# Slot release of the weight-chunk stream: the chunk-used semaphore replaced by completion counts on the matmuls of each phase

A Trainium2 kernel in raw Bass, reviewed for correctness before it was run.

## The reference

~~~python
import jax, jax.numpy as jnp
from jax import lax
import numpy as np
D_MODEL = 1024
BATCH = 1
SEQ = 256
DEPTH = 2
A_HEADS = 8
A_HEAD_DIM = 64
A_LATENT = 128
IDX_HEADS = 8
IDX_DIM = 32
TOPK_MAX = 256
Q_BLOCK = 128
R_HEADS = 4
R_DK = 128
R_DV = 128
R_CHUNK = 128
CONV_WIDTH = 31
P_HEADS = 8
P_NKEYS = 128
P_EXPERTS = P_NKEYS * P_NKEYS
P_QDIM = 256
P_TOPK = 16
P_TOKEN_BLOCK = 128
EPS = 1e-6
IN_SIZES = (A_HEADS * A_HEAD_DIM,
            A_LATENT,
            IDX_HEADS * IDX_DIM,
            IDX_DIM,
            IDX_HEADS,
            R_HEADS * R_DK,
            R_HEADS * R_DK,
            R_HEADS * R_DV,
            R_HEADS * R_DV)
W_IN_COLS = sum(IN_SIZES)
MIX_WIDTH = A_HEADS * A_HEAD_DIM + R_HEADS * R_DV
kernel_name = 'hybrid_dsa_retention_conformer_peer'
def rms_norm(x, g):
    xf = x.astype(jnp.float32)
    y = xf * lax.rsqrt(jnp.mean(xf * xf, axis=-1, keepdims=True) + EPS)
    return (y * g.astype(jnp.float32)).astype(x.dtype)
def layer_norm(x, g, b):
    xf = x.astype(jnp.float32)
    mu = jnp.mean(xf, axis=-1, keepdims=True)
    var = jnp.mean(jnp.square(xf - mu), axis=-1, keepdims=True)
    y = (xf - mu) * lax.rsqrt(var + EPS)
    return (y * g.astype(jnp.float32) + b.astype(jnp.float32)).astype(x.dtype)
def dsa_sparse_attention(q_a, c_kv, q_idx, k_idx, w_idx, w_uk, w_uv):
    B, L, _ = q_a.shape
    topk = min(TOPK_MAX, L // 4)
    n_blk = L // Q_BLOCK
    q_a = q_a.reshape(B, L, A_HEADS, A_HEAD_DIM)
    q_lat = jnp.einsum('bshd,hcd->bshc', q_a, w_uk)
    q_idx = q_idx.reshape(B, L, IDX_HEADS, IDX_DIM)
    w_idx = w_idx * (IDX_HEADS ** -0.5)
    to_blocks = lambda t: t.reshape((B, n_blk, Q_BLOCK) + t.shape[2:]).swapaxes(0, 1)
    key_pos = jnp.arange(L)
    scale = A_HEAD_DIM ** -0.5
    def block(args):
        ql, qi, wi, blk = args
        q_pos = blk * Q_BLOCK + jnp.arange(Q_BLOCK)
        rel = jax.nn.relu(jnp.einsum('bqhd,bsd->bqhs', qi, k_idx))
        score = jnp.einsum('bqhs,bqh->bqs', rel, wi)
        causal = key_pos[None, :] <= q_pos[:, None]
        score = jnp.where(causal[None], score, -jnp.inf)
        _, idx = lax.top_k(score, topk)
        valid = idx <= q_pos[None, :, None]
        c_sel = jax.vmap(lambda c, i: c[i])(c_kv, idx)
        logits = jnp.einsum('bqhc,bqkc->bqhk', ql, c_sel).astype(jnp.float32) * scale
        logits = jnp.where(valid[:, :, None, :], logits, -jnp.inf)
        p = jax.nn.softmax(logits, axis=-1).astype(c_sel.dtype)
        return jnp.einsum('bqhk,bqkc->bqhc', p, c_sel)
    o_lat = lax.map(block, (to_blocks(q_lat), to_blocks(q_idx), to_blocks(w_idx),
                            jnp.arange(n_blk)))
    o_lat = o_lat.swapaxes(0, 1).reshape(B, L, A_HEADS, A_LATENT)
    out = jnp.einsum('bshc,hcd->bshd', o_lat, w_uv)
    return out.reshape(B, L, A_HEADS * A_HEAD_DIM)
def rotary(x):
    L, d = x.shape[1], x.shape[-1]
    inv_freq = 1.0 / (10000.0 ** jnp.linspace(0.0, 1.0, d // 2, dtype=jnp.float32))
    ang = jnp.arange(L, dtype=jnp.float32)[:, None] * inv_freq[None, :]
    cos = jnp.cos(ang)[None, :, None, :]
    sin = jnp.sin(ang)[None, :, None, :]
    x1 = x[..., 0::2]
    x2 = x[..., 1::2]
    return jnp.stack([x1 * cos - x2 * sin, x1 * sin + x2 * cos], axis=-1).reshape(x.shape)
def chunkwise_retention(q, k, v):
    B, L, _ = q.shape
    C = R_CHUNK
    N = L // C
    f32 = jnp.float32
    q = rotary(q.astype(f32).reshape(B, L, R_HEADS, R_DK))
    k = rotary(k.astype(f32).reshape(B, L, R_HEADS, R_DK)) * (R_DK ** -0.5)
    v = v.astype(f32).reshape(B, L, R_HEADS, R_DV)
    log_g = jnp.log1p(-jnp.exp2(-5.0 - jnp.arange(R_HEADS, dtype=f32)))
    pos = jnp.arange(C, dtype=f32)
    diff = pos[:, None] - pos[None, :]
    decay = jnp.where(diff >= 0, jnp.exp(jnp.maximum(diff, 0.0)[None] * log_g[:, None, None]), 0.0)
    xi = jnp.exp((pos + 1.0)[None, :] * log_g[:, None])
    zeta = jnp.exp((C - 1.0 - pos)[None, :] * log_g[:, None])
    g_chunk = jnp.exp(C * log_g)
    chunks = lambda t: t.reshape(B, N, C, R_HEADS, t.shape[-1]).transpose(1, 0, 3, 2, 4)
    qc, kc, vc = chunks(q), chunks(k), chunks(v)
    inner = jnp.einsum('nbhce,nbhse->nbhcs', qc, kc) * decay
    inner = jnp.einsum('nbhcs,nbhse->nbhce', inner, vc)
    def step(state, inp):
        qn, kn, vn = inp
        cross = jnp.einsum('bhcd,bhde->bhce', qn, state) * xi[None, :, :, None]
        state = state * g_chunk[None, :, None, None] + jnp.einsum(
            'bhcd,bhce->bhde', kn * zeta[None, :, :, None], vn)
        return state, cross
    state0 = jnp.zeros((B, R_HEADS, R_DK, R_DV), f32)
    _, cross = lax.scan(step, state0, (qc, kc, vc))
    out = (inner + cross).transpose(1, 0, 3, 2, 4).reshape(B, L, R_HEADS, R_DV)
    mu = jnp.mean(out, axis=-1, keepdims=True)
    var = jnp.mean(jnp.square(out - mu), axis=-1, keepdims=True)
    return (out - mu) * lax.rsqrt(var + EPS)
def attention_retention_mixer(h, w_in, kv_norm, w_uk, w_uv, w_o):
    B, L, _ = h.shape
    proj = h @ w_in
    points = np.cumsum(IN_SIZES)[:-1].tolist()
    qa, ckv, qi, ki, wi, rq, rk, rv, rg = jnp.split(proj, points, axis=-1)
    ckv = rms_norm(ckv, kv_norm)
    a_out = dsa_sparse_attention(qa, ckv, qi, ki, wi, w_uk, w_uv)
    ret = chunkwise_retention(rq, rk, rv).reshape(B, L, R_HEADS * R_DV).astype(h.dtype)
    b_out = jax.nn.silu(rg) * ret
    return jnp.concatenate([a_out, b_out], axis=-1) @ w_o
def conformer_conv_module(h, w_pw1, b_pw1, w_dw, b_dw, ln_g, ln_b, w_pw2, b_pw2):
    D = h.shape[-1]
    a = h @ w_pw1 + b_pw1
    a = a[..., :D] * jax.nn.sigmoid(a[..., D:])
    y = lax.conv_general_dilated(a, w_dw[:, None, :], window_strides=(1,),
                                 padding=((CONV_WIDTH - 1, 0),),
                                 dimension_numbers=('NWC', 'WIO', 'NWC'),
                                 feature_group_count=D) + b_dw
    y = jax.nn.silu(layer_norm(y, ln_g, ln_b))
    return y @ w_pw2 + b_pw2
def peer_ffn(h, w_q, sub_keys, u, v):
    B, L, D = h.shape
    T = B * L
    xf = h.reshape(T, D)
    q = (xf @ w_q).reshape(T, P_HEADS, 2, P_QDIM // 2)
    s1 = jnp.einsum('thd,kd->thk', q[:, :, 0], sub_keys[0])
    s2 = jnp.einsum('thd,kd->thk', q[:, :, 1], sub_keys[1])
    v1, i1 = lax.top_k(s1, P_TOPK)
    v2, i2 = lax.top_k(s2, P_TOPK)
    cand = (v1[..., :, None] + v2[..., None, :]).reshape(T, P_HEADS, P_TOPK * P_TOPK)
    sv, ci = lax.top_k(cand, P_TOPK)
    e1 = jnp.take_along_axis(i1, ci // P_TOPK, axis=-1)
    e2 = jnp.take_along_axis(i2, ci % P_TOPK, axis=-1)
    eidx = (e1 * P_NKEYS + e2).reshape(T, P_HEADS * P_TOPK)
    gate = jax.nn.softmax(sv.astype(jnp.float32), axis=-1).astype(h.dtype).reshape(T, P_HEADS * P_TOPK)
    n_blk = T // P_TOKEN_BLOCK
    def block(args):
        xb, ib, gb = args
        hb = jnp.einsum('td,tkd->tk', xb, u[ib])
        act = jax.nn.gelu(hb, approximate=False) * gb
        return jnp.einsum('tk,tkd->td', act, v[ib])
    out = lax.map(block, (xf.reshape(n_blk, P_TOKEN_BLOCK, D),
                          eidx.reshape(n_blk, P_TOKEN_BLOCK, -1),
                          gate.reshape(n_blk, P_TOKEN_BLOCK, -1)))
    return out.reshape(B, L, D)
def setup_inputs(seed: int = 0) -> dict:
    key = jax.random.key(seed)
    ks = iter(jax.random.split(key, 32))
    n_even = (DEPTH + 1) // 2
    n_odd = DEPTH // 2
    D = D_MODEL
    def nrm(shape, scale):
        return jax.random.normal(next(ks), shape, jnp.float32) * scale
    def gain(shape):
        return 1.0 + nrm(shape, 0.01)
    return {
        'x': nrm((BATCH, SEQ, D), 1.0),
        'mix_norm_e': gain((n_even, D)),
        'w_in': nrm((n_even, D, W_IN_COLS), D ** -0.5),
        'kv_norm': gain((n_even, A_LATENT)),
        'w_uk': nrm((n_even, A_HEADS, A_LATENT, A_HEAD_DIM), A_HEAD_DIM ** -0.5),
        'w_uv': nrm((n_even, A_HEADS, A_LATENT, A_HEAD_DIM), A_LATENT ** -0.5),
        'w_o': nrm((n_even, MIX_WIDTH, D), MIX_WIDTH ** -0.5),
        'mix_norm_o': gain((n_odd, D)),
        'conv_w1': nrm((n_odd, D, 2 * D), D ** -0.5),
        'conv_b1': nrm((n_odd, 2 * D), 0.01),
        'conv_dw': nrm((n_odd, CONV_WIDTH, D), CONV_WIDTH ** -0.5),
        'conv_dw_b': nrm((n_odd, D), 0.01),
        'conv_ln_g': gain((n_odd, D)),
        'conv_ln_b': nrm((n_odd, D), 0.01),
        'conv_w2': nrm((n_odd, D, D), D ** -0.5),
        'conv_b2': nrm((n_odd, D), 0.01),
        'ffn_norm': gain((DEPTH, D)),
        'peer_wq': nrm((DEPTH, D, P_HEADS * P_QDIM), D ** -0.5),
        'peer_keys': nrm((DEPTH, 2, P_NKEYS, P_QDIM // 2), (P_QDIM // 2) ** -0.5),
        'peer_u': nrm((DEPTH, P_EXPERTS, D), D ** -0.5),
        'peer_v': nrm((DEPTH, P_EXPERTS, D), D ** -0.5),
        'final_norm': gain((D,)),
    }
def reference(x, mix_norm_e, w_in, kv_norm, w_uk, w_uv, w_o, mix_norm_o, conv_w1, conv_b1,
              conv_dw, conv_dw_b, conv_ln_g, conv_ln_b, conv_w2, conv_b2, ffn_norm,
              peer_wq, peer_keys, peer_u, peer_v, final_norm):
    for layer in range(DEPTH):
        j = layer // 2
        if layer % 2 == 0:
            h = rms_norm(x, mix_norm_e[j])
            x = x + attention_retention_mixer(h, w_in[j], kv_norm[j], w_uk[j], w_uv[j], w_o[j])
        else:
            h = rms_norm(x, mix_norm_o[j])
            x = x + conformer_conv_module(h, conv_w1[j], conv_b1[j], conv_dw[j], conv_dw_b[j],
                                          conv_ln_g[j], conv_ln_b[j], conv_w2[j], conv_b2[j])
        h = rms_norm(x, ffn_norm[layer])
        x = x + peer_ffn(h, peer_wq[layer], peer_keys[layer], peer_u[layer], peer_v[layer])
    return rms_norm(x, final_norm)
_drawn_inputs = setup_inputs
def setup_inputs(seed=0):
    import zlib
    import numpy as np
    out = dict(_drawn_inputs(seed))
    spreads = {}
    factors = {'kv_norm': 8.0,
     'mix_norm_o': 8.0,
     'conv_b1': 8.0,
     'conv_dw_b': 5.412,
     'conv_ln_g': 8.0,
     'conv_ln_b': 8.0,
     'conv_b2': 7.175,
     'ffn_norm': 8.0,
     'peer_wq': 3.087,
     'peer_keys': 3.084,
     'peer_u': 3.387,
     'peer_v': 3.053,
     'final_norm': 5.512}
    for name, (base, spread) in spreads.items():
        noise = np.random.default_rng([zlib.crc32(name.encode()), seed]).standard_normal(out[name].shape)
        drawn = base * np.exp(spread * noise) if base else spread * noise
        out[name] = __import__('jax').numpy.asarray(drawn.astype(out[name].dtype))
    for name, factor in factors.items():
        out[name] = (out[name] * factor).astype(out[name].dtype)
    return out
~~~

## The kernel before

This version failed with a data race:

~~~text
RaceCondition: Single-core race (core 0)
WRITE(stream) without proper synchronization with prior op READ(stream) which is PE instruction #501, but this WRITE is only synchronized with PE instructions through #500. The current op is SDMA packets on HWDGE queue of SP (qSPDynamicHW) engines 0,1,2,3,4,5,6,7,8,9,10,11,12,13,14,15 (#21 on engine 0).
Prior Instruction I-4377 :  PE Matmult wait:S[chunk_loaded0]>=16 out=[dt.float32@pm_set:[[2048, 128], [1, 256]]] in=[dt.float32@stream_set:[[8192, 128], [1, 256]], dt.float32@mixbuf_set:[[2048, 128], [1, 128]]] start_tensor_calc=True stop_tensor_calc=False tile_size=(128, 128) tile_position=(0, 0) 
Current Instruction I-80 :  SP DMACopy wait:S[chunk_used]>=1 out=[dt.float32@stream_set:[[8192, 128], [1, 2048]]] in=[dt.float32@wq_dram_set:[[2048, 128], [1, 2048]]] queue=qSPDynamicHW mode=Copy oob_is_err=True cce_op=AluOpType.bypass single_packet=False ant_dge_precooked=True  update:S[chunk_loaded0]+=16
~~~

Parts that the change does not touch are left out, as marked.

~~~python
import concourse.bass as bass
from concourse import mybir
from contextlib import ExitStack
import numpy as np
P = 128
D = 1024
KD = D // P
TILES = 2
SEQ = TILES * P
LAYERS = 2
A_HEADS, A_DIM, LATENT = 8, 64, 128
I_HEADS, I_DIM = 8, 32
TOPK = SEQ // 4
R_HEADS, R_D = 4, 128
TAPS = 31
HIST = TAPS - 1
P_HEADS, P_TOP = 8, 16
PICKS = P_HEADS * P_TOP
EPS = 1e-6
C_QA = 0
C_CKV = C_QA + A_HEADS * A_DIM
C_QI = C_CKV + LATENT
C_KI = C_QI + I_HEADS * I_DIM
C_WI = C_KI + I_DIM
C_RQ = C_WI + I_HEADS
C_RK = C_RQ + R_HEADS * R_D
C_RV = C_RK + R_HEADS * R_D
C_RG = C_RV + R_HEADS * R_D
C_END = C_RG + R_HEADS * R_D
W_PARTS = [(C_CKV, C_RQ), (C_QA, C_CKV), (C_RQ, C_RK), (C_RK, C_RV), (C_RV, C_RG), (C_RG, C_END)]
TOKENS = TILES * P
WCOLS = 256
CHUNK = KD * WCOLS
SLOTS = 4
E2_CHUNK = CHUNK // D
E_CHUNKS = P // E2_CHUNK
E2_HALF = P // 2
GROUP = 8
GROUPS = TOKENS // GROUP
BIG = P * TOKENS
MASKED = -(2.0 ** 126)
TAKEN = -(2.0 ** 127)
OFF = -1e30
LOWEST = -3e38
NORM_TILE = [0, 1] * 5
FIN = 8
C_WO = 0
C_WQ = [4, 4 + P_HEADS + 2 * E_CHUNKS + KD + 4]
C_U = [c + P_HEADS for c in C_WQ]
C_V = [c + E_CHUNKS for c in C_U]
C_W1 = C_V[0] + E_CHUNKS
C_W2 = C_W1 + KD
CP_DW, CP_BA, CP_BG, CP_DWB, CP_G, CP_B = 0, KD * TAPS, KD * TAPS + KD, KD * TAPS + 2 * KD, KD * TAPS + 3 * KD, KD * TAPS + 4 * KD
CP_NORM = CP_B + KD
CP = CP_NORM + 4 * KD
def hybrid_decoder_trunk_kernel(nc, x, w_in, kv_norm, uk_t, uv_w, w_o, rot, decay,
                                w1, chan, w2, b2, final_gain, wq, keys_t, u0, u1, v0, v1, out):
    f32, u32 = mybir.dt.float32, mybir.dt.uint32
    ALU, ACT, AX = mybir.AluOpType, mybir.ActivationFunctionType, mybir.AxisListType
# ... lines 60 to 62 left out
    with ctx:
        def sb(name, shape, dt=f32):
            return ctx.enter_context(nc.sbuf_tensor(name, shape, dt))
        def sem(name):
            return ctx.enter_context(nc.semaphore(name))
        big = sb("big", [P, BIG])
        stream = sb("stream", [P, SLOTS, CHUNK])
        x_tok = sb("x_tok", [P, TILES, D])
        h_tok = sb("h_tok", [P, TILES, D])
# ... lines 72 to 88 left out
        best_ab = sb("best_ab", [P, 2, 2, P_TOP], u32)
        gate_sum = sb("gate_sum", [P, TILES * P_HEADS])
        ss = sb("ss", [P, len(NORM_TILE)])
        root = sb("root", [P, len(NORM_TILE)])
# ... lines 93 to 101 left out
        def in_big(*dims):
# ... lines 103 to 106 left out
            sizes = {names[i]: dims[i] for i in range(len(dims) - 1)}
            return v if len(dims) == 1 else v.rearrange(f"p ({' '.join(names)}) -> p {' '.join(names)}", **sizes)
        glu = in_big(KD, HIST + TOKENS)
        y_t = in_big(KD, TOKENS)
# ... lines 111 to 169 left out
        side = ctx.enter_context(nc.psum_tensor("side", [P, 4, 512], f32))
        side_flat = side[:, :, :].rearrange("p b c -> p (b c)")
        pm = ctx.enter_context(nc.psum_tensor("pm", [P, 4 * 512], f32))
        x_loaded = [sem(f"x_loaded{t}") for t in range(TILES)]
        w_in_loaded = [sem(f"w_in_loaded{i}") for i in range(len(W_PARTS))]
        rot_loaded, uk_loaded, small_loaded, decay_loaded = sem("rot_loaded"), sem("uk_loaded"), sem("small_loaded"), sem("decay_loaded")
        const_ready = sem("const_ready")
        row_loaded = sem("row_loaded")
        norm_root, h_ready, h_t_ps, h_t_ready = sem("norm_root"), sem("h_ready"), sem("h_t_ps"), sem("h_t_ready")
        x_ready = sem("x_ready")
        bias_added = sem("bias_added")
        proj_ps = sem("proj_ps")
        proj_read = [sem(f"proj_read{b}") for b in range(4)]
        ckv_root, c_ready = sem("ckv_root"), sem("c_ready")
        idx_ps, rel_ready, score_ready, causal_ready = sem("idx_ps"), sem("rel_ready"), sem("score_ready"), sem("causal_ready")
        taken_ready, mask_ready = sem("taken_ready"), sem("mask_ready")
        rot_ready = sem("rot_ready")
        ki_copied = sem("ki_copied")
        rg_sig = sem("rg_sig")
        ret_s_ps, ret_s_ready, ret_ps = sem("ret_s_ps"), sem("ret_s_ready"), sem("ret_ps")
        gn_var, gn_rooted, b_ready, b_t_ps, b_t_ready = sem("gn_var"), sem("gn_rooted"), sem("b_ready"), sem("b_t_ps"), sem("b_t_ready")
        ql_ps, ql_ready = sem("ql_ps"), sem("ql_ready")
        logit_ps, logit_ready, expo_ready, prob_ready = sem("logit_ps"), sem("logit_ready"), sem("attn_exp"), sem("prob_ready")
        p_t_ps, p_t_ready, o_ps, o_ready, a_ps, a_ready = (sem(n) for n in ("p_t_ps", "p_t_ready", "o_ps", "o_ready", "a_ps", "a_ready"))
        wo_ps = sem("wo_ps")
        chunk_loaded, chunk_used = [sem(f"chunk_loaded{i}") for i in range(SLOTS)], sem("chunk_used")
        q_ps, q_t_ready, s_ps, s_read = sem("q_ps"), sem("q_t_ready"), sem("s_ps"), sem("s_read")
        lead_ready, gate_exp, picks_ready = sem("lead_ready"), sem("gate_exp"), sem("picks_ready")
        picks_ps, picks_t_ready = sem("picks_ps"), sem("picks_t_ready")
        u_ps, gelu_ready = sem("u_ps"), sem("gelu_ready")
        hot1_ready, hot2_ready, gated_ready, gate_ps, gate_done, v_ps = (
            sem(n) for n in ("hot1_ready", "hot2_ready", "gated_ready", "gate_ps", "gate_done", "v_ps"))
        pw_ps, sig_ready, glu_ready = sem("pw_ps"), sem("sig_ready"), sem("glu_ready")
        conv_steps, mu_ps, yc_ready, ysq_ready, var_ps, root_ready, u_ready, zsig_ready, z_ready = (
            sem(n) for n in ("conv_steps", "mu_ps", "yc_ready", "ysq_ready", "var_ps", "root_ready", "u_ready", "zsig_ready", "z_ready"))
        w2_ps = sem("w2_ps")
        stored = sem("stored")
        block = ctx.enter_context(nc.Block())
        retention_ps = [side[:, 0:2, :], pm[:, 512:1536].rearrange("p (b c) -> p b c", b=2)]
        retained_ps = [side_flat[:, 1024:1536], pm[:, 1536:2048]]
        b_t_at = [side_flat[:, 0:512], pm[:, 0:512]]
        absorbed_ps = [side[:, 0:2, :], pm[:, 1024:2048].rearrange("p (b c) -> p b c", b=2)]
        logits_at = [side_flat[:, 0:A_HEADS * P], pm[:, 0:A_HEADS * SEQ]]
        p_t_at = [side_flat[:, 1024:2048], pm[:, :]]
        o_at = [side_flat[:, 0:1024], pm[:, 512:1536]]
        a_at = [side_flat[:, 1536:2048], pm[:, 1536:2048]]
        wo_at = [[side_flat[:, c * 512:c * 512 + WCOLS] for c in range(4)], [pm[:, c * 512:c * 512 + WCOLS] for c in range(4)]]
        def norm_at(e):
            if e in (2, 6, 7, 8):
                return side_flat[:, 1024:2048] if e in (2, 7) else side_flat[:, 0:1024]
            return pm[:, 1024:2048] if e in (1, 5) else pm[:, 0:1024]
        q_at = [side[:, n, :] for n in range(2)]
        s_at = [side[:, 2 + n, :] for n in range(2)]
        u_at = [pm[:, n * 512:(n + 1) * 512] for n in range(2)]
        gate_at = [pm[:, (2 + n) * 512:(3 + n) * 512] for n in range(2)]
        v_at = [[side[:, 2 * t + c, :] for c in range(2)] for t in range(TILES)]
        w2_at = [pm[:, t * D:(t + 1) * D] for t in range(TILES)]
        def head_slot(h):
            return (h % 2) * 2 + h // 2
        PROJ = [("ckv", 0, 0), ("ckv", 1, 0), ("qi", 0, 0), ("ki", 0, 0), ("qi", 1, 0), ("ki", 1, 0), ("qa", 0, 1), ("c_t", 0, 0),
                ("rq", 0, 2), ("rk", 0, 3), ("rv", 0, 4), ("rg", 0, 5),
                ("qa", 1, 1), ("rk", 1, 3), ("rq", 1, 2), ("rv", 1, 4), ("rg", 1, 5)]
        def job_of(kind, i=0):
            return next(n for n, (k, j, _) in enumerate(PROJ) if (k, j) == (kind, i))
        @block.sync
        def _(sp):
            for t in range(TILES):
                sp.dma_start(x_tok[:, t, :], x[t * P:(t + 1) * P, :]).then_inc(x_loaded[t], 16)
                if t == 0:
                    sp.dma_start(chan_sb[:, :], chan).then_inc(small_loaded, 16)
            for i, (a, b) in enumerate(W_PARTS):
                sp.dma_start(w_part[i].rearrange("p k c -> p (k c)"), w_in[:, KD * a:KD * b]).then_inc(w_in_loaded[i], 16)
                if i == 0:
                    sp.dma_start(kvg, kv_norm.broadcast_to([P, LATENT])).then_inc(uk_loaded, 16)
                    sp.dma_start(ukt_sb, uk_t).then_inc(uk_loaded, 16)
                    sp.dma_start(uvw_sb, uv_w).then_inc(uk_loaded, 16)
                    sp.dma_start(rot_sb, rot).then_inc(rot_loaded, 16)
                    sp.dma_start(decay_sb[0], decay[:, :, 0:P]).then_inc(decay_loaded, 16)
            sp.dma_start(keys_sb[:, :, :, :], keys_t).then_inc(small_loaded, 16)
            sp.dma_start(row[:, :], b2.broadcast_to([P, D])).then_inc(row_loaded, 16)
            def load_chunks(first, view):
                for c in range(view.shape[0]):
                    n = first + c
                    if n >= SLOTS:
                        sp.wait_ge(chunk_used, n - SLOTS + 1)
                    else:
                        sp.wait_ge(ret_s_ready, 1)
                    sp.dma_start(stream[:, n % SLOTS, :], view[c, :, :]).then_inc(chunk_loaded[n % SLOTS], 16)
            load_chunks(C_WO, w_o[0:2, :, :])
            sp.wait_ge(ql_ps, 2)
            sp.wait_ge(taken_ready, 2)
            sp.dma_start(decay_sb[1], decay).then_inc(decay_loaded, 16)
            load_chunks(C_WO + 2, w_o[2:4, :, :])
            for i in range(LAYERS):
                load_chunks(C_WQ[i], wq[i, :, :, :])
                load_chunks(C_U[i], u_l[i])
                for c in range(E_CHUNKS):
                    n = C_V[i] + c
                    sp.wait_ge(chunk_used, n - SLOTS + 1)
                    sp.dma_start(stream[:, n % SLOTS, :], v_l[i][:, c * CHUNK:(c + 1) * CHUNK]).then_inc(chunk_loaded[n % SLOTS], 16)
                if i == 0:
                    load_chunks(C_W1, w1)
                    load_chunks(C_W2, w2)
                    sp.wait_ge(bias_added, 1)
                    sp.dma_start(row[:, :], final_gain.broadcast_to([P, D])).then_inc(row_loaded, 16)
            for t in range(TILES):
                sp.wait_ge(h_ready, FIN + t + 1)
                sp.dma_start(out[t * P:(t + 1) * P, :], h_tok[:, t, :]).then_inc(stored, 16)
            sp.wait_ge(stored, 16 * TILES)
        @block.gpsimd
        def _(pool):
            pool.memset(ident[:, :], 1.0)
            pool.memset(mean_w[:, :], 1.0 / D)
            pool.memset(eps[:, :], EPS)
            pool.iota(iota[:, :], [[1, P]], base=0, channel_multiplier=0,
                      allow_small_or_imprecise_dtypes=True).then_inc(const_ready, 1)
            pool.wait_ge(const_ready, 1)
            pool.affine_select(out=ident[:, :], in_=ident[:, :], compare_op=ALU.is_equal, fill=0.0, base=0,
                               pattern=[[-1, P]], channel_multiplier=1).then_inc(const_ready, 1)
            c0 = C_KI - C_CKV
            pool.wait_ge(w_in_loaded[0], 16)
            for k in range(KD):
                last = pool.tensor_copy(ki_w[:, k, :].rearrange("p (g c) -> p g c", g=4),
                                        w_part[0][:, k, c0:c0 + I_DIM].unsqueeze(1).broadcast_to([P, 4, I_DIM]))
# ... lines 294 to 300 left out
            def gate_columns(i, half, g):
                n = (2 * i + half) * GROUPS + g
                pool.wait_ge(hot2_ready, n + 1)
                pool.tensor_tensor(hot2[n % 2], hot2[n % 2], picks_t[:, 2, g * GROUP:(g + 1) * GROUP].unsqueeze(2).broadcast_to([P, GROUP, E2_HALF]),
                                   ALU.mult).then_inc(gated_ready, 1)
            for i in range(LAYERS):
                for half in range(2):
# ... lines 308 to 310 left out
        def _(sc):
            def norm(e):
                t = NORM_TILE[e]
                if e < 2:
                    sc.wait_ge(x_loaded[t], 16)
                else:
                    sc.wait_ge(x_ready, e - 1)
                sc.activation(h_tok[:, t, :], x_tok[:, t, :], ACT.Square, accum_out=ss[:, e:e + 1])
# ... lines 319 to 323 left out
            def read(kind, t):
                n = job_of(kind, t)
                sc.wait_ge(proj_ps, n + 1)
                return pm[:, (n % 4) * 512:(n % 4) * 512 + 512], proj_read[n % 4]
            def columns(t):
                return slice(t * P, (t + 1) * P)
            def keep_latents(t):
                ps, done = read("ckv", t)
# ... lines 332 to 399 left out
            def keep_query(i, h):
                n = i * P_HEADS + h
                sc.wait_ge(q_ps, n + 1)
                if n >= 2:
                    sc.wait_ge(s_ps, n - 1)
                sc.copy(q_t[:, h % 2, :], q_at[h % 2]).then_inc(q_t_ready, 1)
            def gelu(i, c):
                n = i * E_CHUNKS + c
                sc.wait_ge(u_ps, n + 1)
                sc.activation(act[:, c * E2_CHUNK:(c + 1) * E2_CHUNK, :], u_at[n % 2].rearrange("p (e t) -> p e t", e=E2_CHUNK),
                              ACT.Gelu).then_inc(gelu_ready, 1)
# ... lines 411 to 417 left out
            def peer(i):
                for h in range(P_HEADS):
                    keep_query(i, h)
                for c in range(E_CHUNKS // 2):
                    gelu(i, c)
                exp_of_gates(i)
                keep_picks(i)
                for c in range(E_CHUNKS // 2, E_CHUNKS):
                    gelu(i, c)
            def gate_of_glu(c):
                sc.wait_ge(pw_ps, c + 1)
                sc.wait_ge(glu_ready, c + 1)
                sc.activation(gate_sig[:, c % 4, :], pm[:, c % 4 * 512 + TOKENS:c % 4 * 512 + 2 * TOKENS], ACT.Sigmoid,
# ... lines 431 to 459 left out
        def _(dve):
            def norm(e):
# ... lines 462 to 465 left out
                if e < FIN:
                    dve.tensor_scalar(h_tok[:, t, :], x_tok[:, t, :], rstd[:, e:e + 1], None, ALU.mult).then_inc(h_ready, 1)
                else:
                    dve.wait_ge(row_loaded, 32)
                    dve.scalar_tensor_tensor(out=h_tok[:, t, :], in0=x_tok[:, t, :], scalar=rstd[:, e:e + 1],
# ... lines 471 to 476 left out
            def keep_input(e):
                t = NORM_TILE[e]
                keep_h_t(e, h_t[:, :, t * P:(t + 1) * P])
            dve.sem_inc(glu_ready, 4)
            norm(0)
            norm(1)
# ... lines 483 to 578 left out
            def add_projected(t, c):
                dve.wait_ge(wo_ps, 4 * t + c + 1)
                xs = x_tok[:, t, c * WCOLS:(c + 1) * WCOLS]
                dve.tensor_tensor(xs, xs, wo_at[t][c], ALU.add)
# ... lines 583 to 601 left out
            def heads(i, h):
                n = i * P_HEADS + h
                both = [(b, j) for b in range(TILES) for j in range(2)]
                scores = {(b, j): s_at[h % 2][:, (2 * b + j) * P:(2 * b + j + 1) * P] for b, j in both}
# ... lines 606 to 656 left out
            def normalise_gates(i):
                dve.drain().then_inc(lead_ready, 1)
                dve.wait_ge(gate_exp, i + 1)
                gates = picks[:, 2, :, :].rearrange("p t (h c) -> p (t h) c", h=P_HEADS)
                dve.tensor_reduce(gate_sum[:, :], gates, AX.X, ALU.add)
                dve.drain()
                dve.reciprocal(gate_sum[:, :], gate_sum[:, :])
                dve.drain()
                dve.tensor_tensor(gates, gates, gate_sum[:, :].unsqueeze(2).broadcast_to([P, TILES * P_HEADS, P_TOP]), ALU.mult) \
                   .then_inc(picks_ready, 1)
            def one_hots(i, half, g):
                n = (2 * i + half) * GROUPS + g
                if n >= 2:
                    dve.wait_ge(gate_ps, n - 1)
                tok = slice(g * GROUP, (g + 1) * GROUP)
                dve.tensor_tensor(hot1[n % 2], iota[:, :].unsqueeze(1).broadcast_to([P, GROUP, P]),
                                  picks_t[:, 0, tok].unsqueeze(2).broadcast_to([P, GROUP, P]), ALU.is_equal).then_inc(hot1_ready, 1)
                dve.tensor_tensor(hot2[n % 2], iota[:, half * E2_HALF:(half + 1) * E2_HALF].unsqueeze(1).broadcast_to([P, GROUP, E2_HALF]),
                                  picks_t[:, 1, tok].unsqueeze(2).broadcast_to([P, GROUP, E2_HALF]), ALU.is_equal).then_inc(hot2_ready, 1)
            def apply_gates(i, half, g):
                n = (2 * i + half) * GROUPS + g
                dve.wait_ge(gate_ps, n + 1)
                cells = act[:, half * E2_HALF:(half + 1) * E2_HALF, g * GROUP:(g + 1) * GROUP]
                dve.tensor_tensor(cells, cells, gate_at[n % 2].rearrange("p (e u) -> p e u", u=GROUP), ALU.mult).then_inc(gate_done, 1)
            def peer(i):
                for h in range(P_HEADS):
                    heads(i, h)
                normalise_gates(i)
                dve.wait_ge(picks_t_ready, i + 1)
                for half in range(2):
                    dve.wait_ge(gelu_ready, i * E_CHUNKS + (half + 1) * E_CHUNKS // 2)
                    one_hots(i, half, 0)
                    for g in range(GROUPS):
                        if g + 1 < GROUPS:
                            one_hots(i, half, g + 1)
                        apply_gates(i, half, g)
                for t in range(TILES):
                    dve.wait_ge(v_ps, i * TILES + t + 1)
                    for c in range(2):
                        xs = x_tok[:, t, c * 512:(c + 1) * 512]
                        last = dve.tensor_tensor(xs, xs, v_at[t][c], ALU.add)
                    last.then_inc(x_ready, 1)
            def conv_tile(c):
                dve.wait_ge(sig_ready, c + 1)
                dve.scalar_tensor_tensor(out=glu[:, c, HIST:HIST + TOKENS], in0=pm[:, c % 4 * 512:c % 4 * 512 + TOKENS],
                                         scalar=chan_sb[:, CP_BA + c:CP_BA + c + 1], in1=gate_sig[:, c % 4, :],
                                         op0=ALU.add, op1=ALU.mult).then_inc(glu_ready, 1)
            def conv_taps(tiles):
                for w in range(TAPS):
                    for c in tiles:
                        src, dst = glu[:, c, w:w + TOKENS], y_t[:, c, :]
                        tap = chan_sb[:, CP_DW + c * TAPS + w:CP_DW + c * TAPS + w + 1]
                        if w == 0:
                            dve.wait_ge(glu_ready, 4 + c + 1)
                            step = dve.tensor_scalar(dst, src, tap, chan_sb[:, CP_DWB + c:CP_DWB + c + 1], ALU.mult, ALU.add)
                        else:
                            dve.wait_ge(conv_steps, tiles[0] * TAPS + 2 * (w - 1) + c % 2 + 1)
                            step = dve.scalar_tensor_tensor(out=dst, in0=src, scalar=tap, in1=dst, op0=ALU.mult, op1=ALU.add)
                        step.then_inc(conv_steps, 1)
            def conv_module():
                dve.memset(glu[:, :, 0:HIST], 0.0)
                for t in range(TILES):
                    dve.wait_ge(row_loaded, 16)
# ... lines 720 to 741 left out
                for t in range(TILES):
                    for half in range(2):
                        dve.wait_ge(w2_ps, 4 * t + 2 * half + 2)
                        xs = x_tok[:, t, half * 512:(half + 1) * 512]
                        last = dve.tensor_tensor(xs, xs, w2_at[t][:, half * 512:(half + 1) * 512], ALU.add)
# ... lines 747 to 775 left out
        def _(pe):
# ... lines 777 to 782 left out
            def product(dst, lhs, rhs):
                for k in range(KD):
                    last = pe.matmul(dst, lhs(k), rhs(k), start=(k == 0), stop=(k == KD - 1))
                return last
            pe.wait_ge(const_ready, 2)
            norm_h_t(0)
            norm_h_t(1)
            pe.wait_ge(h_t_ready, 2)
            def project(kind, t, before_last=None):
# ... lines 792 to 797 left out
                if kind == "ckv":
                    product(ps[:, 0:LATENT], lambda k: h[:, k, :], lambda k: w[:, k, 0:LATENT])
                    c0 = C_WI - C_CKV
                    last = product(ps[:, LATENT:LATENT + I_HEADS], lambda k: h[:, k, :], lambda k: w[:, k, c0:c0 + I_HEADS])
                elif kind == "qi":
                    c0 = C_QI - C_CKV
                    for i in range(2):
                        last = product(ps[:, i * P:(i + 1) * P], lambda k: w[:, k, c0 + i * P:c0 + (i + 1) * P], lambda k: h[:, k, :])
                elif kind == "ki":
                    pe.wait_ge(ki_copied, 1)
                    last = product(ps[:, 0:P], lambda k: ki_w[:, k, :], lambda k: h[:, k, :])
                elif kind == "qa":
                    for i in range(4):
                        last = product(ps[:, i * P:(i + 1) * P], lambda k: w[:, k, i * P:(i + 1) * P], lambda k: h[:, k, :])
                elif kind in ("rq", "rk"):
                    for i in range(2):
                        for a in range(2):
# ... lines 815 to 817 left out
                            last = product(ps[:, (2 * i + a) * P:(2 * i + a + 1) * P], lambda k: w[:, k, c0:c0 + 2 * R_D - 1:2],
                                           lambda k: h[:, k, :])
                else:
                    last = product(ps[:, :], lambda k: h[:, k, :], lambda k: w[:, k, :])
                last.then_inc(proj_ps, 1)
# ... lines 823 to 868 left out
            def absorb(t):
                pe.wait_ge(uk_loaded, 48)
                if t:
                    for b in (2, 3):
                        pe.wait_ge(proj_read[b], 3)
                else:
                    pe.wait_ge(rel_ready, 2)
                n = job_of("qa", t)
# ... lines 877 to 901 left out
                        c0 = (k * A_HEADS + h) * P
                        last = pe.transpose(p_t_at[t][:, c0:c0 + P], logit[t][:, h * s + k * P:h * s + (k + 1) * P], ident[:, :])
                last.then_inc(p_t_ps, 1)
            def latent_sums(t):
                pe.wait_ge(p_t_ready, t + 1)
                for half in range(2):
                    for k in range(t + 1):
                        last = pe.matmul(o_at[t][:, half * 512:(half + 1) * 512], c_tok[:, k, :], p_t[t][:, k, half * 512:(half + 1) * 512],
                                         start=(k == 0), stop=(k == t))
                last.then_inc(o_ps, 1)
            def attended_values(t):
                pe.wait_ge(o_ready, t + 1)
                for h in range(A_HEADS):
                    last = pe.matmul(a_at[t][(h % 2) * A_DIM:(h % 2 + 1) * A_DIM, (h // 2) * P:(h // 2 + 1) * P],
                                     uvw_sb[:, h * A_DIM:(h + 1) * A_DIM], o_t[t][:, h * P:(h + 1) * P], start=True, stop=True)
                last.then_inc(a_ps, 1)
            def chunk(n):
                pe.wait_ge(chunk_loaded[n % SLOTS], 16 * (n // SLOTS + 1))
                return stream[:, n % SLOTS, :]
            def output_product(t, c):
                pe.wait_ge(a_ready, t + 1)
                pe.wait_ge(b_t_ready, t + 1)
                w = chunk(C_WO + c).rearrange("p (k c) -> p k c", k=KD)
                last = product(wo_at[t][c], lambda k: mix_t[t][:, k, :], lambda k: w[:, k, :])
                last.then_inc(wo_ps, 1)
                if t:
                    pe.sem_inc(chunk_used, 1)
            for kind, t in (("ckv", 0), ("ckv", 1), ("qi", 0), ("ki", 0), ("qi", 1), ("ki", 1)):
                project(kind, t)
            index_products(0)
            project("qa", 0)
            transpose_latents()
            index_products(1)
            project("rq", 0)
            absorb(0)
            project("rk", 0)
            logit_products(0)
            project("rv", 0)
            project("rg", 0)
            transpose_probs(0)
            retention_scores(0)
            pe.wait_ge(ret_s_ready, 1)
            latent_sums(0)
            retain(0)
            project("qa", 1)
            attended_values(0)
            transpose_retained(0)
            absorb(1)
            output_product(0, 0)
            output_product(0, 1)
            logit_products(1)
            for c in range(2, 4):
                output_product(0, c)
            pe.wait_ge(logit_ready, 2)
            project("rk", 1)
            def queries(i, h):
                n = i * P_HEADS + h
                w = chunk(C_WQ[i] + h).rearrange("p (k c) -> p k c", k=KD)
                if n >= 2:
                    pe.wait_ge(q_t_ready, n - 1)
                for j in range(2):
                    last = product(q_at[h % 2][:, j * TOKENS:(j + 1) * TOKENS], lambda k: w[:, k, j * P:(j + 1) * P], lambda k: h_t[:, k, :])
                last.then_inc(q_ps, 1)
                pe.sem_inc(chunk_used, 1)
            def scores(i, h):
                n = i * P_HEADS + h
                pe.wait_ge(q_t_ready, n + 1)
                if n >= 2:
                    pe.wait_ge(s_read, n - 1)
                for t in range(TILES):
                    for j in range(2):
                        last = pe.matmul(s_at[h % 2][:, (2 * t + j) * P:(2 * t + j + 1) * P],
                                         q_t[:, h % 2, j * TOKENS + t * P:j * TOKENS + (t + 1) * P], keys_sb[:, i, j, :], start=True, stop=True)
                last.then_inc(s_ps, 1)
            def expert_inputs(i, c):
                n = i * E_CHUNKS + c
                w = chunk(C_U[i] + c).rearrange("p (k e c) -> p k e c", k=KD, e=E2_CHUNK)
                if n >= 2:
                    pe.wait_ge(gelu_ready, n - 1)
                for e in range(E2_CHUNK):
                    last = product(u_at[n % 2][:, e * TOKENS:(e + 1) * TOKENS], lambda k: w[:, k, e, :], lambda k: h_t[:, k, :])
                last.then_inc(u_ps, 1)
                pe.sem_inc(chunk_used, 1)
            def transpose_picks(i):
                pe.wait_ge(picks_ready, i + 1)
                for q in range(3):
                    for t in range(TILES):
                        last = pe.transpose(q_at[q // 2][:, q % 2 * TOKENS + t * P:q % 2 * TOKENS + (t + 1) * P], picks[:, q, t, :], ident[:, :])
                last.then_inc(picks_ps, 1)
            def gates_of_experts(i, half, g):
                n = (2 * i + half) * GROUPS + g
                pe.wait_ge(hot1_ready, n + 1)
                pe.wait_ge(gated_ready, n + 1)
                if n >= 2:
                    pe.wait_ge(gate_done, n - 1)
                dst = gate_at[n % 2].rearrange("p (e u) -> p u e", u=GROUP)
                for u in range(GROUP):
                    last = pe.matmul(dst[:, u, :], hot1[n % 2][:, u, :], hot2[n % 2][:, u, :], start=True, stop=True)
                last.then_inc(gate_ps, 1)
            def expert_outputs(i, c):
                w = chunk(C_V[i] + c).rearrange("p (e c) -> p e c", e=E2_CHUNK)
                first, end = c == 0, c == E_CHUNKS - 1
                for t in range(TILES):
                    for e in range(E2_CHUNK):
                        for k in range(2):
                            last = pe.matmul(v_at[t][k], act[:, c * E2_CHUNK + e, t * P:(t + 1) * P], w[:, e, k * 512:(k + 1) * 512],
                                             start=(first and e == 0), stop=(end and e == E2_CHUNK - 1))
                    if end:
                        last.then_inc(v_ps, 1)
                pe.sem_inc(chunk_used, 1)
            def peer(i):
                pe.wait_ge(h_t_ready, 4 + 4 * i)
                queries(i, 0)
                for h in range(1, P_HEADS):
                    queries(i, h)
                    scores(i, h - 1)
                scores(i, P_HEADS - 1)
                for c in range(E_CHUNKS // 2):
                    expert_inputs(i, c)
                transpose_picks(i)
                for c in range(E_CHUNKS // 2, E_CHUNKS):
                    expert_inputs(i, c)
                    if c > E_CHUNKS // 2:
                        gates_of_experts(i, 0, c - E_CHUNKS // 2 - 1)
                gates_of_experts(i, 0, GROUPS - 1)
                pe.wait_ge(gate_done, (2 * i + 1) * GROUPS)
                for c in range(E_CHUNKS // 2):
                    expert_outputs(i, c)
                    gates_of_experts(i, 1, c)
                pe.wait_ge(gate_done, (2 * i + 2) * GROUPS)
                for c in range(E_CHUNKS // 2, E_CHUNKS):
                    expert_outputs(i, c)
            def conv_module():
                pe.wait_ge(h_t_ready, 6)
                for c in range(KD):
                    w = chunk(C_W1 + c).rearrange("p (k c) -> p k c", k=KD)
                    pe.wait_ge(glu_ready, c + 1)
                    for j in range(2):
                        last = product(pm[:, c % 4 * 512 + j * TOKENS:c % 4 * 512 + (j + 1) * TOKENS],
                                       lambda k: w[:, k, j * P:(j + 1) * P], lambda k: h_t[:, k, :])
                    last.then_inc(pw_ps, 1)
                    pe.sem_inc(chunk_used, 1)
                pe.wait_ge(conv_steps, KD * TAPS)
                product(side[:, 0, 0:TOKENS], lambda k: mean_w[:, :], lambda k: y_t[:, k, :]).then_inc(mu_ps, 1)
                pe.wait_ge(ysq_ready, 1)
                product(side[:, 1, 0:TOKENS], lambda k: mean_w[:, :], lambda k: z_t[:, k, :]).then_inc(var_ps, 1)
                pe.wait_ge(z_ready, 1)
                for t in range(TILES):
                    for c in range(4):
                        w = chunk(C_W2 + c).rearrange("p (k c) -> p k c", k=KD)
                        product(w2_at[t][:, c * WCOLS:(c + 1) * WCOLS], lambda k: z_t[:, k, t * P:(t + 1) * P], lambda k: w[:, k, :]).then_inc(w2_ps, 1)
                        if t:
                            pe.sem_inc(chunk_used, 1)
            transpose_probs(1)
            latent_sums(1)
            norm_h_t(2)
            attended_values(1)
            pe.wait_ge(a_ready, 2)
            project("rq", 1)
            project("rv", 1)
            retention_scores(1)
            retain(1)
            project("rg", 1)
            transpose_retained(1)
            for c in range(4):
                output_product(1, c)
            norm_h_t(3)
            peer(0)
            norm_h_t(4)
            norm_h_t(5)
            conv_module()
            norm_h_t(6)
            norm_h_t(7)
            peer(1)
def rotary_table():
    freq = (1.0 / (np.float32(10000.0) ** np.linspace(0.0, 1.0, R_D // 2, dtype=np.float32))).astype(np.float32)
    ang = (np.tile(freq, 2)[:, None] * np.arange(SEQ, dtype=np.float32)[None, :]).astype(np.float32)
    return np.stack([np.cos(ang), np.sin(ang)], axis=1).astype(np.float32)
def decay_table():
    log_g = np.log1p(-np.exp2(-5.0 - np.arange(R_HEADS)))
    diff = np.arange(P)[None, :] - np.arange(P)[:, None]
    near = np.where(diff[:, None, :] >= 0, np.exp(np.maximum(diff, 0)[:, None, :] * log_g[None, :, None]), 0.0)
    far = np.exp((diff + P)[:, None, :] * log_g[None, :, None])
    return (np.concatenate([near, far], axis=2)[:, [0, 2, 1, 3]] * R_D ** -0.5).astype(np.float32)
def kernel(**inputs):
    import concourse.bacc as bacc
    from concourse.bass_utils import run_bass_kernel_spmd
    a = {k: np.asarray(v) for k, v in inputs.items()}
    def channels(v):
        return v.reshape(-1, P).T
    def chunks(w):
        return w.reshape(KD, P, -1, WCOLS).transpose(2, 1, 0, 3).reshape(-1, P, CHUNK)
    def inputs_of_experts(u):
        return u.reshape(P, E_CHUNKS, E2_CHUNK, KD, P).transpose(1, 4, 3, 2, 0).reshape(E_CHUNKS, P, CHUNK)
    w_in = a["w_in"][0].reshape(KD, P, C_END).transpose(1, 0, 2)
    parts = [None] * len(W_PARTS)
    for n, (first, end) in enumerate(sorted(W_PARTS)):
        parts[n] = w_in[:, :, first:end].reshape(P, KD * (end - first))
    taps = a["conv_dw"][0].T.reshape(KD, P, TAPS).transpose(1, 0, 2).reshape(P, KD * TAPS)
    arrays = {
        "x": a["x"][0],
# ... lines 1103 to 1125 left out
    args = [nc.dram_tensor(n, v.shape, mybir.dt.from_np(v.dtype), kind="ExternalInput").ap() for n, v in arrays.items()]
    out = nc.dram_tensor("out_dram", (SEQ, D), mybir.dt.float32, kind="ExternalOutput").ap()
    hybrid_decoder_trunk_kernel(nc, *args, out)
    r = run_bass_kernel_spmd(nc, [arrays], core_ids=[0])
    return r.results[0]["out_dram"].reshape(1, SEQ, D)
~~~

## The change

The four-slot weight stream used to be released by a semaphore that the PE sequencer raised after each chunk, and that increment did not prove that the chunk's last matmul had finished reading. The change drops this semaphore. A helper, `multiplied(n)`, maps each chunk number to the semaphore and count raised by the last matmul that reads it: `wo_ps`, `q_ps`, `u_ps`, `v_used`, `pw_ps` or `w2_ps`. For expert outputs a new `v_used` counts each chunk on the last matmul of token tile 1, and VectorE uses its final count in place of the second `v_ps` increment.

~~~diff
--- before.py
+++ after.py
@@ -191,15 +191,15 @@
         ql_ps, ql_ready = sem("ql_ps"), sem("ql_ready")
         logit_ps, logit_ready, expo_ready, prob_ready = sem("logit_ps"), sem("logit_ready"), sem("attn_exp"), sem("prob_ready")
         p_t_ps, p_t_ready, o_ps, o_ready, a_ps, a_ready = (sem(n) for n in ("p_t_ps", "p_t_ready", "o_ps", "o_ready", "a_ps", "a_ready"))
         wo_ps = sem("wo_ps")
-        chunk_loaded, chunk_used = [sem(f"chunk_loaded{i}") for i in range(SLOTS)], sem("chunk_used")
+        chunk_loaded = [sem(f"chunk_loaded{i}") for i in range(SLOTS)]
         q_ps, q_t_ready, s_ps, s_read = sem("q_ps"), sem("q_t_ready"), sem("s_ps"), sem("s_read")
         lead_ready, gate_exp, picks_ready = sem("lead_ready"), sem("gate_exp"), sem("picks_ready")
         picks_ps, picks_t_ready = sem("picks_ps"), sem("picks_t_ready")
         u_ps, gelu_ready = sem("u_ps"), sem("gelu_ready")
-        hot1_ready, hot2_ready, gated_ready, gate_ps, gate_done, v_ps = (
-            sem(n) for n in ("hot1_ready", "hot2_ready", "gated_ready", "gate_ps", "gate_done", "v_ps"))
+        hot1_ready, hot2_ready, gated_ready, gate_ps, gate_done, v_ps, v_used = (
+            sem(n) for n in ("hot1_ready", "hot2_ready", "gated_ready", "gate_ps", "gate_done", "v_ps", "v_used"))
         pw_ps, sig_ready, glu_ready = sem("pw_ps"), sem("sig_ready"), sem("glu_ready")
         conv_steps, mu_ps, yc_ready, ysq_ready, var_ps, root_ready, u_ready, zsig_ready, z_ready = (
             sem(n) for n in ("conv_steps", "mu_ps", "yc_ready", "ysq_ready", "var_ps", "root_ready", "u_ready", "zsig_ready", "z_ready"))
         w2_ps = sem("w2_ps")
@@ -246,13 +246,24 @@
                     sp.dma_start(rot_sb, rot).then_inc(rot_loaded, 16)
                     sp.dma_start(decay_sb[0], decay[:, :, 0:P]).then_inc(decay_loaded, 16)
             sp.dma_start(keys_sb[:, :, :, :], keys_t).then_inc(small_loaded, 16)
             sp.dma_start(row[:, :], b2.broadcast_to([P, D])).then_inc(row_loaded, 16)
+            def multiplied(n):
+                for i in (1, 0):
+                    if C_W1 <= n < C_WQ[1]:
+                        return (w2_ps, 4 + n - C_W2 + 1) if n >= C_W2 else (pw_ps, n - C_W1 + 1)
+                    if n >= C_V[i]:
+                        return v_used, i * E_CHUNKS + n - C_V[i] + 1
+                    if n >= C_U[i]:
+                        return u_ps, i * E_CHUNKS + n - C_U[i] + 1
+                    if n >= C_WQ[i]:
+                        return q_ps, i * P_HEADS + n - C_WQ[i] + 1
+                return wo_ps, 4 + n - C_WO + 1
             def load_chunks(first, view):
                 for c in range(view.shape[0]):
                     n = first + c
                     if n >= SLOTS:
-                        sp.wait_ge(chunk_used, n - SLOTS + 1)
+                        sp.wait_ge(*multiplied(n - SLOTS))
                     else:
                         sp.wait_ge(ret_s_ready, 1)
                     sp.dma_start(stream[:, n % SLOTS, :], view[c, :, :]).then_inc(chunk_loaded[n % SLOTS], 16)
             load_chunks(C_WO, w_o[0:2, :, :])
@@ -264,9 +275,9 @@
                 load_chunks(C_WQ[i], wq[i, :, :, :])
                 load_chunks(C_U[i], u_l[i])
                 for c in range(E_CHUNKS):
                     n = C_V[i] + c
-                    sp.wait_ge(chunk_used, n - SLOTS + 1)
+                    sp.wait_ge(*multiplied(n - SLOTS))
                     sp.dma_start(stream[:, n % SLOTS, :], v_l[i][:, c * CHUNK:(c + 1) * CHUNK]).then_inc(chunk_loaded[n % SLOTS], 16)
                 if i == 0:
                     load_chunks(C_W1, w1)
                     load_chunks(C_W2, w2)
@@ -690,9 +701,12 @@
                         if g + 1 < GROUPS:
                             one_hots(i, half, g + 1)
                         apply_gates(i, half, g)
                 for t in range(TILES):
-                    dve.wait_ge(v_ps, i * TILES + t + 1)
+                    if t:
+                        dve.wait_ge(v_used, (i + 1) * E_CHUNKS)
+                    else:
+                        dve.wait_ge(v_ps, i + 1)
                     for c in range(2):
                         xs = x_tok[:, t, c * 512:(c + 1) * 512]
                         last = dve.tensor_tensor(xs, xs, v_at[t][c], ALU.add)
                     last.then_inc(x_ready, 1)
@@ -923,10 +937,8 @@
                 pe.wait_ge(b_t_ready, t + 1)
                 w = chunk(C_WO + c).rearrange("p (k c) -> p k c", k=KD)
                 last = product(wo_at[t][c], lambda k: mix_t[t][:, k, :], lambda k: w[:, k, :])
                 last.then_inc(wo_ps, 1)
-                if t:
-                    pe.sem_inc(chunk_used, 1)
             for kind, t in (("ckv", 0), ("ckv", 1), ("qi", 0), ("ki", 0), ("qi", 1), ("ki", 1)):
                 project(kind, t)
             index_products(0)
             project("qa", 0)
@@ -961,9 +973,8 @@
                     pe.wait_ge(q_t_ready, n - 1)
                 for j in range(2):
                     last = product(q_at[h % 2][:, j * TOKENS:(j + 1) * TOKENS], lambda k: w[:, k, j * P:(j + 1) * P], lambda k: h_t[:, k, :])
                 last.then_inc(q_ps, 1)
-                pe.sem_inc(chunk_used, 1)
             def scores(i, h):
                 n = i * P_HEADS + h
                 pe.wait_ge(q_t_ready, n + 1)
                 if n >= 2:
@@ -980,9 +991,8 @@
                     pe.wait_ge(gelu_ready, n - 1)
                 for e in range(E2_CHUNK):
                     last = product(u_at[n % 2][:, e * TOKENS:(e + 1) * TOKENS], lambda k: w[:, k, e, :], lambda k: h_t[:, k, :])
                 last.then_inc(u_ps, 1)
-                pe.sem_inc(chunk_used, 1)
             def transpose_picks(i):
                 pe.wait_ge(picks_ready, i + 1)
                 for q in range(3):
                     for t in range(TILES):
@@ -1005,11 +1015,12 @@
                     for e in range(E2_CHUNK):
                         for k in range(2):
                             last = pe.matmul(v_at[t][k], act[:, c * E2_CHUNK + e, t * P:(t + 1) * P], w[:, e, k * 512:(k + 1) * 512],
                                              start=(first and e == 0), stop=(end and e == E2_CHUNK - 1))
-                    if end:
+                    if t:
+                        last.then_inc(v_used, 1)
+                    elif end:
                         last.then_inc(v_ps, 1)
-                pe.sem_inc(chunk_used, 1)
             def peer(i):
                 pe.wait_ge(h_t_ready, 4 + 4 * i)
                 queries(i, 0)
                 for h in range(1, P_HEADS):
@@ -1039,20 +1050,17 @@
                     for j in range(2):
                         last = product(pm[:, c % 4 * 512 + j * TOKENS:c % 4 * 512 + (j + 1) * TOKENS],
                                        lambda k: w[:, k, j * P:(j + 1) * P], lambda k: h_t[:, k, :])
                     last.then_inc(pw_ps, 1)
-                    pe.sem_inc(chunk_used, 1)
-                pe.wait_ge(conv_steps, KD * TAPS)
+                    pe.wait_ge(conv_steps, KD * TAPS)
                 product(side[:, 0, 0:TOKENS], lambda k: mean_w[:, :], lambda k: y_t[:, k, :]).then_inc(mu_ps, 1)
                 pe.wait_ge(ysq_ready, 1)
                 product(side[:, 1, 0:TOKENS], lambda k: mean_w[:, :], lambda k: z_t[:, k, :]).then_inc(var_ps, 1)
                 pe.wait_ge(z_ready, 1)
                 for t in range(TILES):
                     for c in range(4):
                         w = chunk(C_W2 + c).rearrange("p (k c) -> p k c", k=KD)
                         product(w2_at[t][:, c * WCOLS:(c + 1) * WCOLS], lambda k: z_t[:, k, t * P:(t + 1) * P], lambda k: w[:, k, :]).then_inc(w2_ps, 1)
-                        if t:
-                            pe.sem_inc(chunk_used, 1)
             transpose_probs(1)
             latent_sums(1)
             norm_h_t(2)
             attended_values(1)
~~~

## The check

The check is the build for the chip, then a run in the instruction-level simulator with its race detector on. The run must end, and the outputs must be finite and agree with the reference within bounds. The ways it can end:

A. it passes
B. a data race: two accesses to the same memory (SBUF, PSUM or DRAM) that nothing orders, a PSUM bank conflict among them
C. a semaphore race: a wait that different increments can meet, or an increment or clear that is not ordered with a wait and can change what the wait sees
D. deadlock or hang: instructions wait on each other for ever, whether the build finds the cycle, the simulator stops, or the run times out
E. NaN or inf turns up in an output or on the way
F. wrong values: finite, but they differ from the reference by more than the check allows
G. a read of memory that was never written or still holds another tile's data, or an access out of bounds
H. the build refuses the kernel: no space, an operand or instruction that the hardware rules do not allow, or a check of the builder such as low-precision accumulation
I. the chip stops the program with an error

## The review, before the run

**The old race.** Chunk 4 overwrote slot 0 while PE #501 could still be reading it, because `pe.sem_inc(chunk_used, 1)` was not tied to that matmul's completion. SP now waits on `multiplied(0) = (wo_ps, 5)`. `wo_ps` is raised by `last.then_inc(wo_ps, 1)`: four times for t=0, then for t=1 c=0. Matmuls finish in program order, so count 5 covers both reads of chunk 0. Closed.

**The map.** The constants are E2_CHUNK=2, E_CHUNKS=64, C_WQ=[4,152], C_U=[12,160], C_V=[76,224], C_W1=140, C_W2=148.
- 0–3 give `wo_ps` 5–8, and 4–11 give `q_ps` 1–8.
- 12–75 give `u_ps` 1–64, and 76–139 give `v_used` 1–64.
- 140–147 give `pw_ps` 1–8, and 148–151 give `w2_ps` 5–8 (the t=1 products).
- 152–159 give `q_ps` 9–16, 160–223 give `u_ps` 65–128, and 224–287 give `v_used` 65–128.

The range test for 140–151 comes before `n >= C_V[0]`, so W1 and W2 do not fall into the V case. Every target is raised by PE alone, in order, on the last reader. Safe.

**`v_used` and `v_ps`.** Each chunk raises `v_used` once at t=1. `v_ps` rises once per layer at t=0. VectorE waits for `v_ps >= i+1` and `v_used >= 64(i+1)`. The counts match, and tile 1's final matmul is covered. Safe.

**Chunk arrival.** Each slot keeps its own semaphore and waits for `16 * (n // SLOTS + 1)`. A slot's next DMA is issued only after PE has consumed the previous one. Safe.

**Removed name.** Every `chunk()` user and both SP load loops are visible, and all uses of `chunk_used` there are gone.

**PSUM, shapes, numerics.** No operand, bank or matmul flag changes.

**conv_module on PE: the least trusted place.** The diff does more than delete the increment here. It removes `pe.wait_ge(conv_steps, KD * TAPS)` at the indentation of the function body and adds it back at the indentation of `last.then_inc(pw_ps, 1)`. The wait is now inside `for c in range(KD)`. Tracing it:
- PE, c=0: `glu_ready >= 1` holds through `dve.sem_inc(glu_ready, 4)`. The products run and `pw_ps` becomes 1. PE then waits for `conv_steps >= 8*31 = 248`.
- ScalarE: `gate_of_glu(0)` can pass on `pw_ps >= 1`, but `gate_of_glu(1)` needs `pw_ps >= 2`.
- VectorE: `conv_tile(0)` can pass and raise `glu_ready` to 5. `conv_tile(1)` needs `sig_ready >= 2`, which needs `pw_ps >= 2`.
- `conv_steps` rises only in `conv_taps`, once per tile and tap. The first tap of tile c waits for `glu_ready >= 4 + c + 1`. Reaching 248 needs all eight tiles, hence `glu_ready` 12 and `pw_ps` 8.
- `pw_ps` 2 comes only from PE's c=1 trip, behind the wait. The cycle is PE → `conv_steps` → `glu_ready` → `sig_ready` → `pw_ps` → PE.

Nothing earlier can have raised `conv_steps`, since the module runs once. With only tile 0 available it stays at 31 or below. The hidden VectorE lines cannot help whatever their order, because the first tap of tile 7 always needs `glu_ready` 12. SP also stalls: chunk 145 needs `pw_ps` 2.

**Could something fail first?** The stall comes in layer 1, after the mixer and the whole of `peer(0)`. Those phases now run with completion-tied releases and otherwise unchanged waits, and no new race was found there. A race that the earlier stop had hidden remains a small possibility.

A 2%, B 3%, C 1%, D 91%, E 0.5%, F 1%, G 0.5%, H 1%, I 0%.

Forecast: D.

## The result

The version deadlocked.

~~~text
DeadlockException: Deadlock detected!
simulate(): machine quiescent with 29 timeline(s) still parked — deadlock:
  core 0 I-1198: parked on SemWait { wait: SyncWait { sync_type: semaphore, id: 179, ant_name: Some("pw_ps"), wait_mode: sem_ge_imm, wait_value: Some(2), wait_reg: None }, receive_overhead_ns: 4 }
  core 0 I-2447: parked on SemWait { wait: SyncWait { sync_type: semaphore, id: 180, ant_name: Some("sig_ready"), wait_mode: sem_ge_imm, wait_value: Some(2), wait_reg: None }, receive_overhead_ns: 7 }
  core 0 I-2449: parked on DeviceAcquire { device: Engine { engine: DVE, component: WAIT_STAGE }, role: OTHER, parts: DeviceParts { mask: 65535, mode: 0 } }
  core 0 I-2451: parked on DeviceAcquire { device: Engine { engine: DVE, component: WAIT_STAGE }, role: OTHER, parts: DeviceParts { mask: 65535, mode: 0 } }
  core 0 I-2453: parked on DeviceAcquire { device: Engine { engine: DVE, component: WAIT_STAGE }, role: OTHER, parts: DeviceParts { mask: 65535, mode: 0 } }
  core 0 I-2455: parked on DeviceAcquire { device: Engine { engine: DVE, component: WAIT_STAGE }, role: OTHER, parts: DeviceParts { mask: 65535, mode: 0 } }
  core 0 I-2457: parked on DeviceAcquire { device: Engine { engine: DVE, component: WAIT_STAGE }, role: OTHER, parts: DeviceParts { mask: 65535, mode: 0 } }
  core 0 I-2459: parked on DeviceAcquire { device: Engine { engine: DVE, component: WAIT_STAGE }, role: OTHER, parts: DeviceParts { mask: 65535, mode: 0 } }
  core 0 I-2461: parked on DeviceAcquire { device: Engine { engine: DVE, component: WAIT_STAGE }, role: OTHER, parts: DeviceParts { mask: 65535, mode: 0 } }
  core 0 I-2463: parked on DeviceAcquire { device: Engine { engine: DVE, component: WAIT_STAGE }, role: OTHER, parts: DeviceParts { mask: 65535, mode: 0 } }
  core 0 I-2471: parked on DeviceAcquire { device: Engine { engine: DVE, component: ISSUE_QUEUE }, role: OTHER, parts: DeviceParts { mask: 65535, mode: 0 } }
  core 0 I-362: parked on SemWait { wait: SyncWait { sync_type: semaphore, id: 179, ant_name: Some("pw_ps"), wait_mode: sem_ge_imm, wait_value: Some(2), wait_reg: None }, receive_overhead_ns: 0 }
  core 0 I-7092: parked on SemWait { wait: SyncWait { sync_type: semaphore, id: 182, ant_name: Some("conv_steps"), wait_mode: sem_ge_imm, wait_value: Some(248), wait_reg: None }, receive_overhead_ns: 12 }
  core 0 I-816: parked on SemWait { wait: SyncWait { sync_type: semaphore, id: 173, ant_name: Some("hot2_ready"), wait_mode: sem_ge_imm, wait_value: Some(65), wait_reg: None }, receive_overhead_ns: 35 }
~~~

## The repair

A later version passed the same check. Against the failing version:

~~~diff
--- before.py
+++ after.py
@@ -1045,19 +1045,19 @@
             def conv_module():
                 pe.wait_ge(h_t_ready, 6)
                 for c in range(KD):
                     w = chunk(C_W1 + c).rearrange("p (k c) -> p k c", k=KD)
                     pe.wait_ge(glu_ready, c + 1)
                     for j in range(2):
                         last = product(pm[:, c % 4 * 512 + j * TOKENS:c % 4 * 512 + (j + 1) * TOKENS],
                                        lambda k: w[:, k, j * P:(j + 1) * P], lambda k: h_t[:, k, :])
                     last.then_inc(pw_ps, 1)
-                    pe.wait_ge(conv_steps, KD * TAPS)
+                pe.wait_ge(conv_steps, KD * TAPS)
                 product(side[:, 0, 0:TOKENS], lambda k: mean_w[:, :], lambda k: y_t[:, k, :]).then_inc(mu_ps, 1)
                 pe.wait_ge(ysq_ready, 1)
                 product(side[:, 1, 0:TOKENS], lambda k: mean_w[:, :], lambda k: z_t[:, k, :]).then_inc(var_ps, 1)
                 pe.wait_ge(z_ready, 1)
                 for t in range(TILES):
                     for c in range(4):
                         w = chunk(C_W2 + c).rearrange("p (k c) -> p k c", k=KD)
                         product(w2_at[t][:, c * WCOLS:(c + 1) * WCOLS], lambda k: z_t[:, k, t * P:(t + 1) * P], lambda k: w[:, k, :]).then_inc(w2_ps, 1)
             transpose_probs(1)
~~~

## Why

**The lines.** The change takes this wait out of the function body of PE's `conv_module` and puts it back inside the loop over `KD` column tiles:

`pe.wait_ge(conv_steps, KD * TAPS)`

In the failing version it follows `last.then_inc(pw_ps, 1)` on every trip. `KD * TAPS` is 8 × 31 = 248, which is the value in the message.

**Code order on each engine.**
- PE: trip c=0 runs its products and raises `pw_ps` to 1. Next comes the wait for `conv_steps >= 248`. The products of trip c=1, whose last matmul raises `pw_ps` to 2, stand after that wait.
- ScalarE: `gate_of_glu(0)` needs `pw_ps` 1 and passes. `gate_of_glu(1)` waits for `pw_ps >= 2`, and its sigmoid stands after the wait.
- VectorE: `conv_tile(1)` waits for `sig_ready >= 2`. Its multiply-add, which raises `glu_ready`, stands after that wait. `conv_taps` raises `conv_steps` only by `step.then_inc(conv_steps, 1)`. The first tap of tile c needs `glu_ready` 4 + c + 1, so tile 7 needs 12, and that takes all eight `conv_tile` calls.

PE therefore waits for 248 taps from VectorE. VectorE waits for the second sigmoid from ScalarE. ScalarE waits for the second `pw_ps` from PE, and that increment lies behind PE's own wait.

**The message.** I-7092 is parked on `conv_steps` 248. I-2447 is parked on `sig_ready` 2. The DVE entries parked on `WAIT_STAGE` and `ISSUE_QUEUE` are that engine's later instructions, held up.

Two entries wait for `pw_ps` 2. The printed code has two such waits: ScalarE's `gate_of_glu(1)`, and SP's wait for chunk 145, since `multiplied(141)` gives `(pw_ps, 2)`. The message does not say which entry is which.

I-816 waits for `hot2_ready` 65. That is `gate_columns` with n = (2·1 + 0)·32 = 64, GpSimd's first step of layer 1, and it only waits downstream. Because `pw_ps` 2 is unmet, PE stands at the wait of trip c=0.

**The repair.** One line is moved back one level, so PE runs all eight trips before it waits for `conv_steps`. `dve.sem_inc(glu_ready, 4)` lets trips 0 to 3 run ahead. Trips 4 to 7 then need `glu_ready` 5 to 8, which `conv_tile(0)` to `conv_tile(3)` supply.

The wait still stands before the `mu_ps` product, which reads the `y_t` that the taps write. The ordering is kept and the cycle is gone, so this cures the fault and does not merely silence the check.

**What has nothing to do with it.** `multiplied(n)`, `v_used`, the changed VectorE wait in `peer` and the removal of `chunk_used` all stay in the passing version. They answer the earlier race. The Trainium skill's PSUM page says that a sequencer-only increment can fire while the preceding matmul is still in flight, and that the increment belongs on the matmul itself. These lines follow that rule, and the later version passed with them unchanged.

**Not settled.** The message says that 29 timelines were parked and prints 14. The order of the calls inside VectorE's `conv_module` lies in left-out lines. The message shows only that VectorE stopped at `sig_ready` 2.

## On a chip

Yes: the waits can never be met, so the engines would hang until the execution timeout. This rests on the code's wait cycle and on the Trainium skill's page "Debugging Trainium Hangs", which lists an unsatisfiable set of semaphore waits as a cause of hangs; no chip run is shown.

## The review in hindsight

The review was right in both the letter and the cause. The deciding step was to treat the removed and re-added `pe.wait_ge(conv_steps, KD * TAPS)` as a move. It compared the indentation and then ran the trip c=0 on PE, ScalarE and VectorE with real counts.

It named `conv_steps >= 248`, `sig_ready >= 2`, `pw_ps` 2 and SP's stall at chunk 145. The three wait values appear in the message, and having two entries on `pw_ps` 2 agrees with the stall of SP, though the message names no chunk. It also closed the question of the left-out VectorE lines by noting that the first tap of tile 7 needs `glu_ready` 12 in any order. The release map that it cleared stands unchanged in the version that passed.

## What to carry to other kernels

When a change deletes a line that closes a loop body, check the indentation of the line that follows: a wait that slides into the loop runs on every trip and may ask for a total that only later trips can produce. For each wait inside a loop, count what can have been raised when the wait is reached, starting with the first trip and following the chain through the other engines. Do this even where the change is about something else, as here, where the slot releases were sound and the version with only the wait moved back passed.
